# A change to a kernel

A Trainium2 kernel in Tile for eight cores. Each change is traced through the code before it is run; then its result is given, and at the end why.

## The inputs

From the reference program:

~~~python
D_MODEL = 2048
BATCH = 1
SEQ = 512
DEPTH = 1
HEAD_DIM = 64
ATTN_HEADS = 16
ATTN_KV_HEADS = 4
ATTN_GROUP = ATTN_HEADS // ATTN_KV_HEADS
ATTN_WIDTH = ATTN_HEADS * HEAD_DIM
KV_WIDTH = ATTN_KV_HEADS * HEAD_DIM
WINDOW = 128
BLOCK = 128
RWKV_HEADS = 16
RWKV_HEAD_SIZE = 64
RWKV_WIDTH = RWKV_HEADS * RWKV_HEAD_SIZE
DECAY_RANK = 64
ICLR_RANK = 64
VRES_RANK = 32
GATE_RANK = 160
SHIFT_WIDTH = 3 * RWKV_WIDTH + DECAY_RANK + ICLR_RANK + GATE_RANK
FFN_HIDDEN = -(-8 * D_MODEL // (3 * 256)) * 256
IN_SPLITS = (ATTN_WIDTH, KV_WIDTH, KV_WIDTH, SHIFT_WIDTH, D_MODEL, D_MODEL)
N_IN = sum(IN_SPLITS)
NORM_EPS = 1e-5
LNX_EPS = 64e-5
kernel_name = 'hybrid_swa_sink_alibi_rwkv7_gated_swiglu'
_drawn_inputs = setup_float32
def setup_float32(seed: int = 0) -> dict:
    key = jax.random.key(0)
    ks = jax.random.split(key, 32)
    L, D, C = DEPTH, D_MODEL, RWKV_WIDTH
    def nrm(k, shape, scale):
        return jax.random.normal(k, shape, jnp.float32) * scale
    def uni(k, shape, lo, hi):
        return jax.random.uniform(k, shape, jnp.float32, lo, hi)
    return {
        'x': nrm(ks[0], (BATCH, SEQ, D), 1.0),
        'norm_mix': 1.0 + nrm(ks[1], (L, D), 0.02),
        'norm_ffn': 1.0 + nrm(ks[2], (L, D), 0.02),
        'norm_final': 1.0 + nrm(ks[3], (D,), 0.02),
        'w_in': nrm(ks[4], (L, D, N_IN), D ** -0.5),
        'attn_sinks': nrm(ks[5], (L, ATTN_HEADS), 0.5),
        'tshift_mix': uni(ks[6], (L, SHIFT_WIDTH), 0.0, 1.0),
        'decay_up': nrm(ks[7], (L, DECAY_RANK, C), 0.1 * DECAY_RANK ** -0.5),
        'decay_bias': uni(ks[8], (L, C), -5.0, 1.0),
        'iclr_up': nrm(ks[9], (L, ICLR_RANK, C), 0.1 * ICLR_RANK ** -0.5),
        'iclr_bias': nrm(ks[10], (L, C), 0.1),
        'gate_up': nrm(ks[11], (L, GATE_RANK, C), GATE_RANK ** -0.5),
        'k_k': 0.85 + nrm(ks[12], (L, C), 0.05),
        'k_a': 1.0 + nrm(ks[13], (L, C), 0.05),
        'r_k': nrm(ks[14], (L, RWKV_HEADS, RWKV_HEAD_SIZE), 0.1),
        'lnx_w': 1.0 + nrm(ks[15], (L, C), 0.02),
        'lnx_b': nrm(ks[16], (L, C), 0.02),
        'vres_down': nrm(ks[17], (L - 1, D, VRES_RANK), D ** -0.5),
        'vres_mix': uni(ks[18], (L - 1, VRES_RANK), 0.0, 1.0),
        'vres_up': nrm(ks[19], (L - 1, VRES_RANK, C), VRES_RANK ** -0.5),
        'vres_bias': 1.0 + nrm(ks[20], (L - 1, C), 0.1),
        'w_branch_attn': nrm(ks[21], (L, ATTN_WIDTH, D), ATTN_WIDTH ** -0.5),
        'w_branch_rwkv': nrm(ks[22], (L, C, D), C ** -0.5),
        'w_out': nrm(ks[23], (L, D, D), D ** -0.5),
        'ffn_gate': nrm(ks[24], (L, D, FFN_HIDDEN), D ** -0.5),
        'ffn_up': nrm(ks[25], (L, D, FFN_HIDDEN), D ** -0.5),
        'ffn_down': nrm(ks[26], (L, FFN_HIDDEN, D), FFN_HIDDEN ** -0.5),
    }
def setup_float32(seed=0):
    import zlib
    import numpy as np
    out = dict(_drawn_inputs(seed))
    spreads = {}
    factors = {'norm_mix': 4.288,
     'norm_ffn': 13.488,
     'norm_final': 25.405,
     'attn_sinks': 154.244,
     'decay_up': 22.786,
     'iclr_up': 4.41,
     'iclr_bias': 4.307,
     'k_k': 45.403,
     'k_a': 3.442,
     'lnx_w': 64.0,
     'lnx_b': 64.0}
    for name, (base, spread) in spreads.items():
        noise = np.random.default_rng([zlib.crc32(name.encode()), seed]).standard_normal(out[name].shape)
        drawn = base * np.exp(spread * noise) if base else spread * noise
        out[name] = __import__('jax').numpy.asarray(drawn.astype(out[name].dtype))
    for name, factor in factors.items():
        out[name] = (out[name] * factor).astype(out[name].dtype)
    return out
def setup_inputs():
    return {k: jnp.asarray(v).astype(jnp.bfloat16) for k, v in setup_float32(0).items()}
~~~

## The kernel

This version passes the check below. Parts that the changes do not touch are left out, as marked.

~~~python
from collections import deque
from contextlib import ExitStack
import numpy as np
import concourse.bass as bass
import concourse.tile as tile
from concourse import mybir
AF = mybir.ActivationFunctionType
OP = mybir.AluOpType
AX = mybir.AxisListType
BF = mybir.dt.bfloat16
F32 = mybir.dt.float32
I16 = mybir.dt.int16
I32T = mybir.dt.int32
ALL = ("core_a", "core_b", "hbm")
T = 512
D = 2048
RG = [list(range(8))]
CDEC = float(np.exp(-0.5))
SQD = float(np.sqrt(2048.0))
def input_shard_spec():
    col = (None, None, ALL)
    vec = (None, ALL)
    return {
        "decay_up": col, "iclr_up": col, "gate_up": col,
        "decay_bias": vec, "iclr_bias": vec, "k_k": vec, "k_a": vec,
        "lnx_w": vec, "lnx_b": vec, "r_k": (None, ALL, None),
        "attn_sinks": vec,
        "w_branch_attn": col, "w_branch_rwkv": col, "w_out": col,
        "ffn_gate": col, "ffn_up": col, "ffn_down": (None, ALL, None),
    }
# ... lines 31 to 50 left out
    mk = np.concatenate([strict, incl, strict, incl, low0.astype(np.int16), lv[0].astype(np.int16)], axis=1)
# ... lines 52 to 57 left out
def kernel(tc, ins, outs):
    nc = tc.nc
    V, S, G, PE = nc.vector, nc.scalar, nc.gpsimd, nc.tensor
# ... lines 61 to 67 left out
    pid = nc.sync.partition_id()
    pidv = nc.vector.partition_id()
    es = ExitStack()
    with es:
        cst = es.enter_context(tc.sbuf_pool(name="cst", bufs=1))
        sp_ = es.enter_context(tc.sbuf_pool(name="sp_", bufs=1))
        tny = es.enter_context(tc.sbuf_pool(name="tny", bufs=2))
        e1 = ExitStack()
        sbe = e1.enter_context(tc.sbuf_pool(name="sbe", bufs=1))
        sb = e1.enter_context(tc.sbuf_pool(name="sb", bufs=1))
        wk = e1.enter_context(tc.sbuf_pool(name="wk", bufs=2))
# ... lines 79 to 82 left out
        ET = mybir.EngineType
# ... lines 84 to 86 left out
        def mmps(shape=(128, 512), dt=F32):
            return psm.tile(list(shape), dt, name="mm", tag="mm")
        def rwps(shape=(128, 512), dt=F32):
            return psr.tile(list(shape), dt, name="rw", tag="rw")
        def rsqrt(x, n, iters=2):
            y = tny.tile([128, n], F32, name="rq_y%d" % n)
            t_ = tny.tile([128, n], F32, name="rq_t%d" % n)
            V.tensor_scalar(y[:].bitcast(I32T), x[:].bitcast(I32T), -0.5, 1597463007.0, OP.mult, OP.add)
            for _ in range(iters):
                V.scalar_tensor_tensor(t_[:], y[:], -0.5, y[:], OP.mult, OP.mult)
                V.tensor_tensor(t_[:], t_[:], x[:], OP.mult)
                V.scalar_tensor_tensor(y[:], t_[:], 1.5, y[:], OP.add, OP.mult)
            return y
        def rsqrt1(x):
            y = tny.tile([128, 1], F32, name="rq_y1")
            t_ = tny.tile([128, 1], F32, name="rq_t1")
            xh = tny.tile([128, 1], F32, name="rq_h1")
            V.tensor_scalar(y[:].bitcast(I32T), x[:].bitcast(I32T), -0.5, 1597463007.0, OP.mult, OP.add)
            V.tensor_scalar(xh[:], x[:], -0.5, None, OP.mult)
            for _ in range(2):
                V.scalar_tensor_tensor(t_[:], y[:], xh[:], y[:], OP.mult, OP.mult)
                V.scalar_tensor_tensor(y[:], t_[:], 1.5, y[:], OP.add, OP.mult)
            return y
        win = ins["w_in"][0, :, :].rearrange("(k p) n -> p k n", p=128)
        cb = cst.tile([128, cb_np.shape[1]], BF, name="cb")
        hTq = [pj.tile([128, 8, 8, 66], BF, name="hT%d" % i) for i in range(2)]
        w_gb = pj.tile([128, 16, 256], BF, name="w_gb")
        w_ga = pj.tile([128, 16, 256], BF, name="w_ga")
        w_rkv = pj.tile([128, 3, 16, 128], BF, name="w_rkv")
        w_r, w_k, w_v = (w_rkv[:, j, :, :] for j in range(3))
        w_lr = pj.tile([128, 16, 288], BF, name="w_lr", tag="w_lr")
        nc.scalar.dma_start(out=cb[:, 0:128], in_=cb_d[:, 0:128])
        ngr = sb.tile([16, 128], BF, name="ngr")
        nc.scalar.dma_start(out=ngr[:], in_=ins["norm_mix"][0, :].rearrange("(k p) -> k p", p=128))
        x64 = sb.tile([128, 1024], BF, name="x64", tag="ya4")
        for h in range(2):
            nc.sync.dma_start(out=x64[64 * h:64 * h + 64, :], in_=ins["x"][0, bass.ds(pid * 64, 64), h * 1024:(h + 1) * 1024])
        prev = nc.sync.snap(((pid + 7) % 8) * 64 + 63)
        xpr = sb.tile([16, 128], BF, name="xpr")
        nc.sync.dma_start(out=xpr[:], in_=ins["x"][0, bass.ds(prev, 1), :].rearrange("a (k p) -> (a k) p", p=128))
        flag = sb.tile([128, 1], F32, name="flag")
        nc.sync.dma_start(out=flag[:], in_=fl_d[0, bass.ds(pid, 1)].partition_broadcast(128))
        prw = sb.tile([16, 128], BF, name="prw")
        G.memset(prw[:], 0.0)
        ts_ = ins["tshift_mix"]
        f32c = cst.tile([128, f32_np.shape[1]], F32, name="f32c")
        nc.scalar.dma_start(out=f32c[:, 514:578], in_=f32_d[:, 514:578])
        nc.scalar.dma_start(out=prw[3:5, :], in_=ts_[0, 3072:3328].rearrange("(a b) -> a b", a=2))
        nc.scalar.dma_start(out=prw[5:6, 0:32], in_=ts_[0:1, 3328:3360])
        nc.scalar.dma_start(out=w_lr[:], in_=win[:, :, 4608:4896])
        for j in range(3):
            nc.sync.dma_start(out=prw[j:j + 1, :], in_=ts_[0:1, bass.ds(pid * 128 + j * 1024, 128)])
        nc.sync.dma_start(out=prw[13:15, :], in_=ins["norm_ffn"][0, bass.ds(pid * 256, 256)].rearrange("(m p) -> m p", p=128))
        for j, n in ((6, "decay_bias"), (7, "iclr_bias"), (8, "k_k"), (9, "k_a"), (11, "lnx_w"), (12, "lnx_b")):
            G.dma_start(out=prw[j:j + 1, :], in_=ins[n][0:1, :])
        G.dma_start(out=prw[10:11, :], in_=ins["r_k"][0:1, :, :].rearrange("a h n -> a (h n)"))
        nc.sync.dma_start(out=w_k, in_=win[:, :, bass.ds(pid * 128 + 2560, 128)])
        dup_up = cst.tile([128, 128], BF, name="dup_up")
        gup = cst.tile([128, 2, 128], BF, name="gup")
# ... lines 146 to 149 left out
        warm = sb.tile([128, T], BF, name="warm")
        V.memset(warm[:], 0.0)
        RS = sb.tile([128, T], F32, name="RS")
        onef = sb.tile([128, 128], F32, name="onef")
        V.memset(onef[:], 1.0)
        hsq = [sbe.tile([128, 8, 66], BF, name="hs%d" % i) for i in range(2)]
        for i in range(2):
            G.memset(hsq[i][:, :, 65:66], 0.0)
        lrs = sb.tile([128, 3, 65], F32, name="lrs")
        G.memset(lrs[:], 0.0)
        mk = cst.tile([128, 6, 128], I16, name="mk")
        slope = cst.tile([128, 2], F32, name="slope")
        sinkb = cst.tile([128, 2], BF, name="sinkb")
        gf = cst.tile([128, 256], BF, name="gf")
        I = cb[:, 0:128]
        BO = cb[:, 128:256]
        CEN = cb[:, 256:384]
        ONES = cb[:, 384:512]
        DUP = cb[:, 512:640]
        LOW0 = cb[:, 640:768]
        LV = [cb[:, 768 + 128 * l:896 + 128 * l] for l in range(7)]
        ALI = f32c[:, 0:256]
# ... lines 172 to 181 left out
        gmix = cst.tile([128, 8, 2], F32, name="gmix")
# ... lines 183 to 186 left out
        pf = cst.tile([128, 16], F32, name="pf")
        omm = cst.tile([128, 8], F32, name="omm")
        ss2 = cst.tile([128, 2], F32, name="ss2")
        junk = sb.tile([128, 1024], BF, name="junk", tag="ya_all")
        xpv = sb.tile([128, 8, 2], F32, name="xpv")
        S.activation(junk[:], x64[:], AF.Square, accum_out=ss2[:, 0:1])
        RSr = sbe.tile([1, 8, 64], F32, name="RSr")
        lrall = sbe.tile([128, 8, 192], BF, name="lrall")
        parts = [t_[:].rearrange("p r k t -> p r (k t)") for t_ in hTq] + [RSr[:], lrall[:]]
        ex = ExitStack()
        cc = ex.enter_context(tc.collective(replica_groups=RG, shared_outs=parts, sems=4, stream="s0"))
        def exchange(i, src):
            inc = cc.remote_dma_broadcast_einops(parts[i], src, remote_sem=cc.sems[i], repeat="R p f -> S p R f")
            cc.wait_inc(cc.sems[i], inc, acquire=[parts[i]])
        for i in range(2):
            tps = rwps((128, 4, 128), BF)
# ... lines 203 to 212 left out
        def allgather(dst, src, pat="R p f -> S p R f", stream=None):
            with tc.collective(replica_groups=RG, shared_outs=[dst], sems=1, stream=stream) as cc:
                (r,) = cc.sems
                inc = cc.remote_dma_broadcast_einops(dst, src, remote_sem=r, repeat=pat)
                cc.wait_inc(r, inc, acquire=[dst])
        for i in range(2):
            exchange(i, hsq[i][:].rearrange("p k t -> p (k t)"))
        ssb = sbe.tile([128, 2, 128], F32, name="ssb")
# ... lines 221 to 224 left out
        ssi = tny.tile([128, 65], F32, name="ssi")
        V.tensor_scalar(ssi[:], ssp[:], 2048e-5, None, OP.add)
        rsl = rsqrt(ssi, 65)
        exchange(2, rsl[0:1, 1:65])
        lrp = mmps((128, 3, 65))
        for m, (c0, n) in enumerate(((0, 128), (128, 128), (256, 32))):
            for k in range(16):
# ... lines 232 to 240 left out
        lrd = sbe.tile([128, 3, 64], F32, name="lrd")
# ... lines 242 to 244 left out
        lra = sbe.tile([128, 3, 64], BF, name="lra")
        S.activation(lra[0:64, 0, :], lrd[0:64, 0, :], AF.Tanh)
        V.tensor_copy(lra[64:128, 0, :], lrd[64:128, 0, :])
        lrt = sbe.tile([128, 2, 64], F32, name="lrt")
# ... lines 249 to 253 left out
        def hold(t_, *src):
            G.tensor_copy(t_, src[0])
        w_qkv = pj.tile([128, 2, 16, 128], BF, name="w_qkv", tag="w_lr")
        w_q = w_qkv[:, 0, :, :]
        w_kv = w_qkv[:, 1, :, :]
        w_b = sp_.tile([128, 2, 8, 256], BF, name="w_b", tag="w_b")
        w_ba, w_br = w_b[:, 0], w_b[:, 1]
        w_o = sp_.tile([128, 16, 256], BF, name="w_o", tag="w_o")
        xmy = sp_.tile([128, 4, 256], BF, name="xmy")
# ... lines 263 to 282 left out
        SC = []
        for c in range(4):
            t_ = sb.tile([128, 2, 4, 128], BF, name="SC%d" % c)
            G.memset(t_[:, 0, :, :], 0.0)
            SC.append(t_)
        Lp = sb.tile([128, 4, 130], F32, name="Lp", tag="Lp")
        G.memset(Lp[:, :, 0:1], 0.0)
        G.memset(Lp[:, :, 129:130], 0.0)
        MT = [None]
        St = [None]
        for i in range(2):
            t_ = sb.tile([128, 128], BF, name="MT%d" % i)
            G.memset(t_[:], 0.0)
            MT.append(t_)
        for i in range(3):
            t_ = sb.tile([128, 128], BF, name="St%d" % i)
            G.memset(t_[:], 0.0)
            St.append(t_)
        X, XT = [], []
        for g in range(2):
            X.append(wk.tile([128, 4, 128], BF, name="X%d" % g))
            XT.append(wk.tile([128, 4, 128], BF, name="XT%d" % g))
            for t_ in (X[g], XT[g]):
                G.tensor_copy(t_[:], I.unsqueeze(1).broadcast_to([128, 4, 128]))
        RSt = RS[:]
        def hrhs(k):
            return hTq[k // 8][:, :, k % 8, 1:65]
        def proj(w, ps=None, k0=0, k1=16):
            ps = ps or mmps()
            for k in range(k0, k1):
                PE.matmul(ps[:], lhsT=w[:, kact[k], :], rhs=hrhs(k), start=(k == 0), stop=(k == 15))
            return ps
        pend = deque()
        def later(n, lhs, rhs, post):
            hold_ = {}
            def one(k):
                if k == 0:
                    hold_["ps"] = mmps()
                PE.matmul(hold_["ps"][:], lhsT=lhs(k), rhs=rhs(k), start=(k == 0), stop=(k == n - 1))
                if k == n - 1:
                    post(hold_["ps"])
            for k in range(n):
                pend.append(lambda k=k: one(k))
        def fill(n):
            for _ in range(n):
                if pend:
                    pend.popleft()()
        def later_proj(w, c0, post):
            later(16, lambda k: w[:, kact[k], c0:c0 + 128], hrhs, post)
        q_sb = sb.tile([128, T], BF, name="q_sb")
        kv_sb = sb.tile([128, T], BF, name="kv_sb")
        k2 = sb.tile([128, T], BF, name="k2")
        vat = sb.tile([128, 4, 64], BF, name="vat")
        ta = sb.tile([128, 2, T], BF, name="ta")
        tb = sb.tile([128, 2, T], BF, name="tb")
        later_proj(w_q, 0, lambda ps: V.scalar_tensor_tensor(q_sb[:], ps[:], 0.125, RSt, OP.mult, OP.mult))
        def kv_post(ps):
            V.tensor_tensor(kv_sb[:], ps[:], RSt, OP.mult)
        later_proj(w_kv, 0, kv_post)
        def gate_post(t_, m):
            def post(ps):
                pr = wk.tile([128, T + 2], F32, name="pr", tag="pr")
                V.tensor_tensor(pr[:, 0:T], ps[:], RSt, OP.mult)
                S.activation(t_[:, m, :], pr[:, 0:T], AF.Tanh, scale=0.5)
            return post
        for t_, w in ((ta, w_ga), (tb, w_gb)):
            for m in range(2):
                later_proj(w, m * 128, gate_post(t_, m))
        f0 = sb.tile([128, 4], F32, name="f0")
        def shift(ps, j, name):
            o = (sb if name == "v_s" else sbe).tile([128, T], BF, name=name)
            pr = wk.tile([128, T + 2], F32, name="pr", tag="pr")
            V.memset(pr[:, 0:2], 0.0)
            V.tensor_tensor(pr[:, 2:514], ps[:], RSt, OP.mult)
            t_ = wk.tile([128, T], F32, name="sht", tag="sht")
            S.activation(t_[:], pr[:, 2:514], AF.Copy, scale=omm[:, j:j + 1])
            V.scalar_tensor_tensor(o[:], pr[:, 1:513], pf[:, j:j + 1], t_[:], OP.mult, OP.add)
            if j < 2:
                G.tensor_copy(f0[:, j:j + 1], t_[:, 0:1])
            return o
        kps = proj(w_k)
        rsps = mmps()
        PE.matmul(rsps[:], lhsT=onef[0:1, :], rhs=RSr[:].rearrange("p r t -> p (r t)"), start=True, stop=True)
        S.copy(RS[:], rsps[:])
        zp = rwps()
        PE.matmul(zp[:], lhsT=dup_up[0:64, :], rhs=lrv[0:64, :, 0, :], start=True, stop=True)
        ap_ = rwps()
        PE.matmul(ap_[:], lhsT=dup_up[64:128, :], rhs=lrv[64:128, :, 0, :], start=True, stop=True)
        k_s = shift(kps, 1, "k_s")
        sq = sbe.tile([128, T], BF, name="sq")
        S.activation(sq[:], k_s[:], AF.Square, scale=pf[:, 8:9])
        sig = sb.tile([128, T], F32, name="sig", tag="sig")
        S.activation(sig[:], zp[:], AF.Tanh, bias=omm[:, 4:5], scale=0.5)
        a_s = sbe.tile([128, T], BF, name="a_s")
# ... lines 377 to 379 left out
        n8 = rwps((128, 8))
        for c in range(4):
            PE.matmul(n8[:, 2 * c:2 * c + 2], lhsT=sq[:, c * 128:(c + 1) * 128], rhs=BO[:, 0:128:64], start=True, stop=True)
        proj(w_r, rps, 4, 16)
        V.tensor_scalar(sig[:], sig[:], 0.5, 0.5, OP.mult, OP.add)
        for c in range(4):
            V.tensor_tensor_scan(Lp[:, c, 1:129], ONES, sig[:, c * 128:(c + 1) * 128], 0.0, OP.mult, OP.add)
        Lc = sbe.tile([128, 4, 130], F32, name="Lc", tag="Lc")
        V.tensor_tensor(Lc[:], Lp[:], Lp[:, :, 64:65].broadcast_to([128, 4, 130]), OP.subtract)
        Ep = sbe.tile([128, 4, 130], BF, name="Ep")
        En = sbe.tile([128, 4, 130], BF, name="En")
        S.activation(Ep[:], Lc[:], AF.Exp, scale=-CDEC)
        S.activation(En[:], Lc[:], AF.Exp, scale=CDEC)
        nx = tny.tile([128, 8], F32, name="nx")
        V.tensor_scalar(nx[:], n8[:], 1e-24, None, OP.max)
        rn8 = rsqrt(nx, 8)
        rnb = sbe.tile([128, 4, 128], BF, name="rnb")
        V.tensor_copy(rnb[:].rearrange("p c (h d) -> p (c h) d", h=2), rn8[:].unsqueeze(2).broadcast_to([128, 8, 64]))
        nn = rwps()
        for c in range(4):
            PE.matmul(nn[:, c * 128:(c + 1) * 128], lhsT=rnb[:, c, :], rhs=I, start=True, stop=True)
        v4 = lambda t_: t_[:].rearrange("p (c t) -> p c t", c=4)
        V.tensor_scalar(a_s[:], a_s[:], 0.5, 0.5, OP.mult, OP.add)
        km = sbe.tile([128, T], BF, name="km")
        V.tensor_scalar(km[:], a_s[:], pf[:, 9:10], omm[:, 3:4], OP.mult, OP.add)
        V.tensor_tensor(km[:], km[:], k_s[:], OP.mult)
        kt = sbe.tile([128, 4, 128], BF, name="kt")
        V.tensor_tensor(kt[:], v4(km), En[:, :, 1:129], OP.mult)
        kkn = sbe.tile([128, T], BF, name="kkn")
        V.scalar_tensor_tensor(kkn[:], k_s[:], pf[:, 8:9], nn[:], OP.mult, OP.mult)
        be = sbe.tile([128, T], BF, name="be")
        V.tensor_tensor(be[:], kkn[:], a_s[:], OP.mult)
        bt = sbe.tile([128, 4, 128], BF, name="bt")
        V.tensor_tensor(bt[:], v4(be), En[:, :, 1:129], OP.mult)
        AR = sbe.tile([128, 4, 2, 128], BF, name="AR")
        V.scalar_tensor_tensor(AR[:, :, 0, :], v4(kkn), -1.0, Ep[:, :, 0:128], OP.mult, OP.mult)
        r_s = shift(rps, 0, "r_s")
# ... lines 417 to 420 left out
        bias = sb.tile([128, 2, 256], F32, name="bias")
        for h in range(2):
            G.tensor_scalar(bias[:, h, :], ALI, slope[:, h:h + 1], None, OP.mult)
        V.tensor_tensor(AR[:, :, 1, :], v4(r_s), Ep[:, :, 1:129], OP.mult)
        vps = proj(w_v)
        gam = sb.tile([128, 4], F32, name="gam")
        V.tensor_tensor(gam[:, 0:3], Lc[:, 0:3, 128], Lp[:, 1:4, 64], OP.add)
        S.activation(gam[:, 0:3], gam[:, 0:3], AF.Exp, scale=-CDEC)
        gp = rwps()
        PE.matmul(gp[:], lhsT=gup[:, 0, :], rhs=lrv[:, :, 1, :], start=True, stop=False)
        PE.matmul(gp[:], lhsT=gup[0:32, 1, :], rhs=lrv[0:32, :, 2, :], start=False, stop=True)
        g_s = sb.tile([128, T], BF, name="g_s")
        S.copy(g_s[:], gp[:])
        fill(3)
        v_s = shift(vps, 2, "v_s")
        rk = sb.tile([128, T], BF, name="rk")
        def tokmaj(src3, name, eng):
            tp = rwps((128, 4, 128), BF)
            for c in range(4):
                PE.transpose(tp[:, c, :], src3[:, c, :], I)
            o = sb.tile([128, 4, 128], BF, name=name)
            eng(o[:], tp[:])
            return o
        sinkf = sb.tile([128, 2], F32, name="sinkf")
        V.tensor_copy(sinkf[:], sinkb[:])
        ya = sb.tile([128, T], BF, name="ya")
        ya_all = sb.tile([128, 8, T], BF, name="ya_all", tag="ya_all")
        Pms = {}
        def attn_kv():
            kd = mmps()
            PE.matmul(kd[:], lhsT=DUP[0:64, :], rhs=kv_sb[0:64, :], start=True, stop=True)
            S.copy(k2[:], kd[:])
            vtp = mmps((128, 4, 64), BF)
            for b in range(4):
                PE.transpose(vtp[:, b, :], kv_sb[64:128, b * 128:(b + 1) * 128], I[64:128, 64:128])
            S.copy(vat[:], vtp[:])
        def attn_scores(b):
            lo = 0 if b else 128
            sc = wk.tile([128, 2, 256], F32, name="sc")
            for h in range(2):
                hp = slice(64 * h, 64 * h + 64)
                ps = mmps((128, 256))
                PE.matmul(ps[:, lo:256], lhsT=q_sb[hp, b * 128:(b + 1) * 128],
                          rhs=k2[hp, (b - 1) * 128 + lo:(b + 1) * 128], start=True, stop=True)
                V.tensor_tensor(sc[:, h, lo:256], ps[:, lo:256], bias[:, h, lo:256], OP.add)
            mx = tny.tile([128, 2], F32, name="mx")
            V.tensor_reduce(mx[:], sc[:, :, lo:256], AX.X, OP.max)
            V.tensor_tensor(mx[:], mx[:], sinkf[:], OP.max)
            nmx = tny.tile([128, 2], F32, name="nmx")
            V.tensor_scalar(nmx[:], mx[:], -1.0, None, OP.mult)
            den = tny.tile([128, 2], F32, name="den")
            Pm = wk.tile([128, 2, 256], BF, name="Pm")
            for h in range(2):
                S.activation(Pm[:, h, lo:256], sc[:, h, lo:256], AF.Exp, bias=nmx[:, h:h + 1], accum_out=den[:, h:h + 1])
            es_ = tny.tile([128, 2], F32, name="es_")
            V.tensor_tensor(es_[:], nmx[:], sinkf[:], OP.add)
            S.activation(es_[:], es_[:], AF.Exp)
            V.tensor_tensor(den[:], den[:], es_[:], OP.add)
            V.reciprocal(den[:], den[:])
            for h in range(2):
                V.tensor_scalar(Pm[:, h, lo:256], Pm[:, h, lo:256], den[:, h:h + 1], None, OP.mult)
            Pms[b] = Pm
        def attn_pv(b):
            j0 = 0 if b else 1
            Pm = Pms.pop(b)
            tp = mmps((128, 2, 2, 128), BF)
            for h in range(2):
                for j in range(j0, 2):
                    PE.transpose(tp[:, h, j, :], Pm[:, h, j * 128:(j + 1) * 128], I)
            PT = wk.tile([128, 2, 2, 128], BF, name="PT")
            S.copy(PT[:, :, j0:2, :], tp[:, :, j0:2, :])
            fill(4)
            op_ = mmps((128, 128))
            for h in range(2):
                hp = slice(64 * h, 64 * h + 64)
                if b:
                    PE.matmul(op_[hp, :], lhsT=vat[:, b - 1, :], rhs=PT[:, h, 0, :], start=True, stop=False)
                PE.matmul(op_[hp, :], lhsT=vat[:, b, :], rhs=PT[:, h, 1, :], start=(b == 0), stop=True)
            S.copy(ya[:, b * 128:(b + 1) * 128], op_[:])
        ms.close()
        for c in range(4):
            for h in range(2):
# ... lines 503 to 508 left out
                else:
                    o = SC[c][:, h, :, :]
                    S.copy(o, ps[:])
                    G.affine_select(o[:, 0:3:2, :], o[:, 0:3:2, :], pattern=[[0, 2], [1, 128]], base=0,
                                    channel_multiplier=-1, compare_op=OP.is_gt, fill=0.0)
                    G.affine_select(o[:, 1:4:2, :], o[:, 1:4:2, :], pattern=[[0, 2], [1, 128]], base=0,
                                    channel_multiplier=-1, compare_op=OP.is_ge, fill=0.0)
                    fill(2)
        s0 = rwps((1, 2))
        PE.matmul(s0[:], lhsT=f0[:, 3:4], rhs=IND32, start=True, stop=True)
        V.tensor_copy(SC[0][0:1, :, 3, 0], s0[:])
        b4_ = lambda m: m.unsqueeze(1).broadcast_to([128, 4, 128])
        for g in range(2):
            ps = [rwps((128, 2, 128)) for _ in range(2)]
            for h in range(2):
                hp = slice(64 * h, 64 * h + 64)
                for j in range(2):
                    PE.matmul(ps[h][:, j, :], lhsT=AR[hp, 2 * g + j, 0, :], rhs=bt[hp, 2 * g + j, :], start=True, stop=True)
                V.copy_predicated(X[g][:, h:4:2, :], mk[:, 4:5, :].broadcast_to([128, 2, 128]), ps[h][:])
            for j in range(2):
                V.copy_predicated(XT[g][:, 2 * j:2 * j + 2, :], mk[:, 5:6, :].broadcast_to([128, 2, 128]), SC[2 * g + j][:, :, 0, :])
            fill(2)
        NO = {}
        for l in range(1, 7):
            for g in range(2):
                t_ = wk.tile([128, 4, 128], BF, name="NO%d" % g, bufs=3)
                for j in range(2):
                    (V if l == 1 else G).tensor_tensor(t_[:, 2 * j:2 * j + 2, :], SC[2 * g + j][:, :, 0, :], LV[l].unsqueeze(1).broadcast_to([128, 2, 128]), OP.mult)
                NO[l, g] = t_
        btok = tokmaj(bt[:], "btok", S.copy)
        ktok = tokmaj(kt[:], "ktok", S.copy)
        vtok = tokmaj(v4(v_s), "vtok", S.copy)
        AQ = [sb.tile([128, 4, 128], BF, name="AQ%d" % g) for g in range(2)]
        tp = rwps((128, 4, 128), BF)
        for c in range(4):
            PE.transpose(tp[:, c, :], AR[:, c, 0, :], I)
        for g in range(2):
            S.copy(AQ[g][:, :, 0:64], tp[:, 2 * g:2 * g + 2, :].rearrange("p c (h d) -> p (c h) d", h=2))
        for g in range(2):
            ps = rwps((128, 4, 64))
            for j in range(4):
                c, h = 2 * g + j // 2, j % 2
                PE.matmul(ps[:, j, :], lhsT=SC[c][:, h, 2, :], rhs=vtok[:, c, 64 * h:64 * h + 64], start=True, stop=True)
            S.copy(AQ[g][:, :, 64:128], ps[:])
        fill(2)
        for l in range(1, 7):
            T1 = []
            for g in range(2):
# ... lines 557 to 559 left out
                t_ = wk.tile([128, 4, 128], BF, name="T1%d" % g)
# ... lines 561 to 563 left out
            if l == 1:
                fill(len(pend) - 64)
                attn_kv()
                V.scalar_tensor_tensor(rk[:], r_s[:], pf[:, 10:11], km[:], OP.mult, OP.mult)
                bps = rwps()
                PE.matmul(bps[:], lhsT=BO, rhs=rk[:], start=True, stop=True)
                bv = sb.tile([128, T], F32, name="bv", tag="sig")
                V.tensor_tensor(bv[:], bps[:], v_s[:], OP.mult)
                V.tensor_scalar(bv[:], bv[:], pf[:, 12:13], None, OP.add)
            if l >= 2 and l < 6:
                attn_scores(l - 2)
            for g in range(2):
                XTn = wk.tile([128, 4, 128], BF, name="XT%d" % g)
                Xn = wk.tile([128, 4, 128], BF, name="X%d" % g)
# ... lines 578 to 583 left out
                for j in range(4):
                    PE.matmul(ps[:, j, :], lhsT=T1[g][:, j, :], rhs=XT[g][:, j, :], start=True, stop=True)
                (V.tensor_copy if l % 2 else S.copy)(XTn[:], ps[:])
                X[g], XT[g] = Xn, XTn
            if l >= 3:
                attn_pv(l - 3)
            else:
                fill(3)
        PQ = []
        for g in range(2):
# ... lines 594 to 596 left out
            t_ = sb.tile([128, 4, 128], BF, name="PQ%d" % g)
# ... lines 598 to 601 left out
        Gs = sb.tile([128, 3, 64], F32, name="Gs")
# ... lines 603 to 626 left out
        Wt = sb.tile([128, 3, 128], BF, name="Wt")
# ... lines 628 to 636 left out
        yr = sb.tile([128, T], BF, name="yr")
        st = tny.tile([128, 8, 6], F32, name="gn_st")
        mv = tny.tile([128, 8, 2], F32, name="gn_mv")
# ... lines 640 to 653 left out
        ve = tny.tile([128, 8], F32, name="gn_v")
        V.tensor_scalar(ve[:], mv[:, :, 1], 64e-5, None, OP.add)
        yrs = rsqrt(ve, 8)
        nmr = tny.tile([128, 8], F32, name="gn_n")
        V.scalar_tensor_tensor(nmr[:], mv[:, :, 0], -1.0, yrs[:], OP.mult, OP.mult)
        fill(1000)
        xT = sp_.tile([128, 2, T], F32, name="xT")
# ... lines 661 to 665 left out
        ma = sb.tile([128, 2, T], F32, name="ma", tag="ya4")
# ... lines 667 to 671 left out
        for g in range(2):
            yn = wk.tile([128, 4, 64], BF, name="yn")
# ... lines 674 to 683 left out
        for g in range(2):
            cs = slice(g * 256, (g + 1) * 256)
            yb = wk.tile([128, 256], F32, name="yb")
# ... lines 687 to 693 left out
        w_u345 = fw.tile([128, 16, 640], BF, name="w_u345")
        yr_all = [fw.tile([128, 8, 256], BF, name="yr_all%d" % g) for g in range(2)]
        w_u01 = fw.tile([128, 16, 512], BF, name="w_u01")
        w_u2 = fw.tile([128, 16, 256], BF, name="w_u2")
# ... lines 698 to 708 left out
        for g in range(2):
            t_ = sp_.tile([128, 2, 256], BF, name="mg%d" % g)
            gs = slice(g * 256, (g + 1) * 256)
            for m in range(2):
# ... lines 713 to 715 left out
                mb = wk.tile([128, 256], F32, name="mb", tag="sht")
# ... lines 717 to 720 left out
        sb = es.enter_context(tc.sbuf_pool(name="sb2", bufs=1, reuse_waits="tile"))
        wk = es.enter_context(tc.sbuf_pool(name="wk2", bufs=2, reuse_waits="tile"))
        mg_all = []
        for g in range(2):
            t_ = sb.tile([128, 8, 512], BF, name="mg_all%d" % g)
# ... lines 726 to 731 left out
        def wout_mm(g, m, ps, k0, k1):
            for k in range(k0, k1):
                PE.matmul(ps[:], lhsT=w_o[:, k, m * 128:(m + 1) * 128], rhs=mg_all[g][:, k, :], start=(k == 0), stop=(k == 15))
        def wout_post(g, m, ps):
            V.scalar_tensor_tensor(x2s[g][:, m, :], ps[:], 0.5, xT[:, m, g * 256:(g + 1) * 256], OP.mult, OP.add)
            V.tensor_scalar(xgs[g][:, m, :], x2s[g][:, m, :], pf[:, 13 + m:14 + m], None, OP.mult)
            S.activation(x2sq[g][:, m, :], x2s[g][:, m, :], AF.Square)
        def xg_gather(g):
# ... lines 740 to 742 left out
            ssr = sb.tile([1, 256], F32, name="ssr%d" % g)
            S.copy(ssr[:], sp[:])
            xga = sb.tile([128, 8, 512], BF, name="xg_all%d" % g)
            ss_all = sb.tile([8, 256], F32, name="ss_all%d" % g)
# ... lines 747 to 753 left out
        def residual(i):
            tp = rwps((128, 256))
            for m in range(2):
                PE.transpose(tp[:, m * 128:(m + 1) * 128], x2s[i // 2][:, m, (i % 2) * 128:(i % 2 + 1) * 128], I32)
            x2tok = sb.tile([128, 256], F32, name="x2tok%d" % i)
            S.copy(x2tok[:], tp[:])
            x2toks.append(x2tok)
        xgs, x2sq = [], []
        for g in range(2):
            x2s.append(sb.tile([128, 2, 256], F32, name="x2_%d" % g))
            xgs.append(sb.tile([128, 2, 256], BF, name="xg_%d" % g))
            x2sq.append(sb.tile([128, 2, 256], BF, name="x2sq%d" % g))
# ... lines 766 to 769 left out
        ps = mmps((128, 256))
# ... lines 771 to 774 left out
        ps = mmps((128, 256))
# ... lines 776 to 782 left out
        def ffn_scales(g):
            s4 = rwps((128, 2))
            for i in range(2):
                PE.matmul(s4[:, i:i + 1], lhsT=s4sb[g][:, i * 128:(i + 1) * 128], rhs=IND32[0:8, 0:1], start=True, stop=True)
            s4s = tny.tile([128, 2], F32, name="s4s")
            V.tensor_scalar(s4s[:], s4[:], 2048e-5, None, OP.add)
            rs4 = rsqrt(s4s, 2)
            rs4b = sb.tile([128, 2, 128], F32, name="rs4b%d" % g)
            V.tensor_copy(rs4b[:], rs4[:].unsqueeze(2).broadcast_to([128, 2, 128]))
            return rs4b
        def ffn_scales2(g, rs4b):
            sp = rwps((128, 256))
            for i in range(2):
                PE.matmul(sp[:, i * 128:(i + 1) * 128], lhsT=rs4b[:, i, :], rhs=I32, start=True, stop=True)
            rsu = sb.tile([128, 256], F32, name="rsu%d" % g)
            rsg = sb.tile([128, 256], F32, name="rsg%d" % g)
            V.tensor_scalar(rsg[:], sp[:], SQD * 0.5, None, OP.mult)
            V.tensor_scalar(rsu[:], sp[:], SQD, None, OP.mult)
            return rsg, rsu
# ... lines 802 to 806 left out
        wd = sb.tile([128, 6, D], BF, name="wd")
# ... lines 808 to 813 left out
        def glu(hid, sc_, pg, pu, gp_, up_, n, j):
            rsg, rsu = sc_
            g2 = wk.tile([128, 256], F32, name="g2", tag="g2")
            th = wk.tile([128, 256], F32, name="th", tag="th")
            u2 = wk.tile([128, 256], F32, name="u2", tag="u2")
            V.tensor_tensor(g2[0:n, :], pg[gp_, :], rsg[gp_, :], OP.mult)
            S.activation(th[0:n, :], g2[0:n, :], AF.Tanh)
            V.tensor_tensor(u2[0:n, :], pu[up_, :], rsu[up_, :], OP.mult)
            V.scalar_tensor_tensor(g2[0:n, :], th[0:n, :], 1.0, g2[0:n, :], OP.add, OP.mult)
            V.tensor_tensor(hid[0:n, j, :], g2[0:n, :], u2[0:n, :], OP.mult)
        fos = {}
        def down(hid, i, mid=None):
            snd = wk.tile([128, D], BF, name="snd", tag="snd")
# ... lines 827 to 840 left out
            rcv = wk.tile([128, 8, 256], BF, name="rcv", tag="rcv")
# ... lines 842 to 845 left out
        def final_a(i, rcv):
            ps = rwps((128, 256))
            for r in range(8):
                PE.matmul(ps[:], lhsT=I, rhs=rcv[:, r, :], start=(r == 0), stop=(r == 7))
            fj = wk.tile([128, 256], F32, name="fj", tag="u2")
            fs = wk.tile([128, 1], F32, name="fs", tag="fs")
            S.activation(fj[:], ps[:], AF.Square, accum_out=fs[:])
            fos[i] = (ps, fs)
        def final_b(i):
            ps, fs = fos.pop(i)
            ps2 = rwps((128, 1))
            PE.matmul(ps2[:], lhsT=B8, rhs=fs[:], start=True, stop=True)
            fr = wk.tile([128, 1], F32, name="fr", tag="fr")
            V.tensor_scalar(fr[:], ps2[:], 1.0 / 2048, 1e-5, OP.mult, OP.add)
            fr = rsqrt1(fr)
            fo = wk.tile([128, 256], BF, name="fo", tag="fo")
            V.scalar_tensor_tensor(fo[:], ps[:], fr[:], gf[:], OP.mult, OP.mult)
            fa = wk.tile([128, 8, 256], BF, name="fa", tag="fa")
            allgather(fa[:], fo[:], stream="f%d" % (i % 2))
            nc.sync.dma_start(out=outs[0][0, i * 128:(i + 1) * 128, :].rearrange("(r t) (c f) -> (t c) r f", r=8, c=8), in_=fa[:])
        rcvs = []
        for g in range(2):
            xgv = xg_all[g][:].rearrange("p r (m t) -> p (r m) t", m=2)
            hid = sb.tile([128, 6, 256], BF, name="hid%d" % g)
            G.memset(hid[64:128, 5, :], 0.0)
            def gumm(wc):
                ps = mmps((128, 256))
                for k in range(16):
                    PE.matmul(ps[:], lhsT=wc[0][:, k, wc[1]:wc[1] + 128], rhs=xgv[:, k, :], start=(k == 0), stop=(k == 15))
                return ps
# ... lines 876 to 895 left out
~~~

## The check

Each version is built for the chip and then run in the instruction-level simulator with its race detector on. The run must end, and the outputs must be finite and agree with the reference within bounds. A version can fail by a data race, a semaphore race, a deadlock, NaN or inf, wrong values, a read of memory that it has not written, or a refusal by the build. The simulator fills memory that was never written with NaN and refuses most reads of bytes that still belong to an earlier tile. Tile gives a tile its slot at its first write; tiles of one tag take their slots in the order in which the code first writes them, while other ready work may be reordered; a deadlock over slots is found when the kernel is built. The race detector takes semaphore waits and drains, with what follows from them, as order. Queue order serves between TensorE's matmuls and transposes, except in the row-tile case below; on another engine it does not order a compute instruction's write after an earlier compute instruction's read, whatever the distance. It also counts as data races, when nothing orders them, two engines on one PSUM bank and 32-partition quadrant, reads included; two matmuls from different row tiles of one tiling mode into one bank and quadrant; and two Pool instructions in which different Q7 cores both read or both write the same 16 partitions, the cores being counted from each operand's start partition. A wait on an engine's compute instruction covers its earlier compute instructions. Most reads of SBUF or PSUM bytes last written under another tensor's name are refused, padding included.

## Change 1, to the kernel above

~~~diff
--- before.py
+++ after.py
@@ -88,7 +88,7 @@
             return psm.tile(list(shape), dt, name="mm", tag="mm")
         def rwps(shape=(128, 512), dt=F32):
             return psr.tile(list(shape), dt, name="rw", tag="rw")
-        def rsqrt(x, n, iters=2):
+        def rsqrt(x, n, iters=2, V=V):
             y = tny.tile([128, n], F32, name="rq_y%d" % n)
             t_ = tny.tile([128, n], F32, name="rq_t%d" % n)
             V.tensor_scalar(y[:].bitcast(I32T), x[:].bitcast(I32T), -0.5, 1597463007.0, OP.mult, OP.add)
@@ -119,8 +119,7 @@
         ngr = sb.tile([16, 128], BF, name="ngr")
         nc.scalar.dma_start(out=ngr[:], in_=ins["norm_mix"][0, :].rearrange("(k p) -> k p", p=128))
         x64 = sb.tile([128, 1024], BF, name="x64", tag="ya4")
-        for h in range(2):
-            nc.sync.dma_start(out=x64[64 * h:64 * h + 64, :], in_=ins["x"][0, bass.ds(pid * 64, 64), h * 1024:(h + 1) * 1024])
+        nc.sync.dma_start(out=x64[:], in_=ins["x"][0, bass.ds(pid * 64, 64), :].rearrange("t (h f) -> h t f", h=2))
         prev = nc.sync.snap(((pid + 7) % 8) * 64 + 63)
         xpr = sb.tile([16, 128], BF, name="xpr")
         nc.sync.dma_start(out=xpr[:], in_=ins["x"][0, bass.ds(prev, 1), :].rearrange("a (k p) -> (a k) p", p=128))
@@ -130,10 +129,10 @@
         G.memset(prw[:], 0.0)
         ts_ = ins["tshift_mix"]
         f32c = cst.tile([128, f32_np.shape[1]], F32, name="f32c")
+        nc.scalar.dma_start(out=w_lr[:], in_=win[:, :, 4608:4896])
         nc.scalar.dma_start(out=f32c[:, 514:578], in_=f32_d[:, 514:578])
         nc.scalar.dma_start(out=prw[3:5, :], in_=ts_[0, 3072:3328].rearrange("(a b) -> a b", a=2))
         nc.scalar.dma_start(out=prw[5:6, 0:32], in_=ts_[0:1, 3328:3360])
-        nc.scalar.dma_start(out=w_lr[:], in_=win[:, :, 4608:4896])
         for j in range(3):
             nc.sync.dma_start(out=prw[j:j + 1, :], in_=ts_[0:1, bass.ds(pid * 128 + j * 1024, 128)])
         nc.sync.dma_start(out=prw[13:15, :], in_=ins["norm_ffn"][0, bass.ds(pid * 256, 256)].rearrange("(m p) -> m p", p=128))
@@ -150,8 +149,10 @@
         warm = sb.tile([128, T], BF, name="warm")
         V.memset(warm[:], 0.0)
         RS = sb.tile([128, T], F32, name="RS")
-        onef = sb.tile([128, 128], F32, name="onef")
+        onef = sb.tile([128, 1], F32, name="onef")
         V.memset(onef[:], 1.0)
+        half = sb.tile([128, 1], F32, name="half")
+        V.memset(half[:], 0.5)
         hsq = [sbe.tile([128, 8, 66], BF, name="hs%d" % i) for i in range(2)]
         for i in range(2):
             G.memset(hsq[i][:, :, 65:66], 0.0)
@@ -190,9 +191,8 @@
         junk = sb.tile([128, 1024], BF, name="junk", tag="ya_all")
         xpv = sb.tile([128, 8, 2], F32, name="xpv")
         S.activation(junk[:], x64[:], AF.Square, accum_out=ss2[:, 0:1])
-        RSr = sbe.tile([1, 8, 64], F32, name="RSr")
         lrall = sbe.tile([128, 8, 192], BF, name="lrall")
-        parts = [t_[:].rearrange("p r k t -> p r (k t)") for t_ in hTq] + [RSr[:], lrall[:]]
+        parts = [t_[:].rearrange("p r k t -> p r (k t)") for t_ in hTq] + [RS[:].rearrange("p (r t) -> p r t", r=8), lrall[:]]
         ex = ExitStack()
         cc = ex.enter_context(tc.collective(replica_groups=RG, shared_outs=parts, sems=4, stream="s0"))
         def exchange(i, src):
@@ -225,7 +225,7 @@
         ssi = tny.tile([128, 65], F32, name="ssi")
         V.tensor_scalar(ssi[:], ssp[:], 2048e-5, None, OP.add)
         rsl = rsqrt(ssi, 65)
-        exchange(2, rsl[0:1, 1:65])
+        exchange(2, rsl[:, 1:65])
         lrp = mmps((128, 3, 65))
         for m, (c0, n) in enumerate(((0, 128), (128, 128), (256, 32))):
             for k in range(16):
@@ -300,9 +300,9 @@
             St.append(t_)
         X, XT = [], []
         for g in range(2):
-            X.append(wk.tile([128, 4, 128], BF, name="X%d" % g))
+            X.append(None)
             XT.append(wk.tile([128, 4, 128], BF, name="XT%d" % g))
-            for t_ in (X[g], XT[g]):
+            for t_ in (XT[g],):
                 G.tensor_copy(t_[:], I.unsqueeze(1).broadcast_to([128, 4, 128]))
         RSt = RS[:]
         def hrhs(k):
@@ -361,9 +361,6 @@
                 G.tensor_copy(f0[:, j:j + 1], t_[:, 0:1])
             return o
         kps = proj(w_k)
-        rsps = mmps()
-        PE.matmul(rsps[:], lhsT=onef[0:1, :], rhs=RSr[:].rearrange("p r t -> p (r t)"), start=True, stop=True)
-        S.copy(RS[:], rsps[:])
         zp = rwps()
         PE.matmul(zp[:], lhsT=dup_up[0:64, :], rhs=lrv[0:64, :, 0, :], start=True, stop=True)
         ap_ = rwps()
@@ -381,7 +378,15 @@
         for c in range(4):
             PE.matmul(n8[:, 2 * c:2 * c + 2], lhsT=sq[:, c * 128:(c + 1) * 128], rhs=BO[:, 0:128:64], start=True, stop=True)
         proj(w_r, rps, 4, 16)
-        V.tensor_scalar(sig[:], sig[:], 0.5, 0.5, OP.mult, OP.add)
+        S.activation(sig[:], sig[:], AF.Identity, bias=half[:], scale=0.5)
+        S.activation(a_s[:], a_s[:], AF.Identity, bias=half[:], scale=0.5)
+        km = sbe.tile([128, T], BF, name="km")
+        S.activation(km[:], a_s[:], AF.Identity, bias=omm[:, 3:4], scale=pf[:, 9:10])
+        n8s = tny.tile([128, 8], F32, name="n8s")
+        V.tensor_scalar(n8s[:], n8[:], 1e-24, None, OP.max)
+        rn8 = rsqrt(n8s, 8, V=G)
+        rnb = sbe.tile([128, 4, 128], BF, name="rnb")
+        G.tensor_copy(rnb[:].rearrange("p c (h d) -> p (c h) d", h=2), rn8[:].unsqueeze(2).broadcast_to([128, 8, 64]))
         for c in range(4):
             V.tensor_tensor_scan(Lp[:, c, 1:129], ONES, sig[:, c * 128:(c + 1) * 128], 0.0, OP.mult, OP.add)
         Lc = sbe.tile([128, 4, 130], F32, name="Lc", tag="Lc")
@@ -390,21 +395,13 @@
         En = sbe.tile([128, 4, 130], BF, name="En")
         S.activation(Ep[:], Lc[:], AF.Exp, scale=-CDEC)
         S.activation(En[:], Lc[:], AF.Exp, scale=CDEC)
-        nx = tny.tile([128, 8], F32, name="nx")
-        V.tensor_scalar(nx[:], n8[:], 1e-24, None, OP.max)
-        rn8 = rsqrt(nx, 8)
-        rnb = sbe.tile([128, 4, 128], BF, name="rnb")
-        V.tensor_copy(rnb[:].rearrange("p c (h d) -> p (c h) d", h=2), rn8[:].unsqueeze(2).broadcast_to([128, 8, 64]))
         nn = rwps()
         for c in range(4):
             PE.matmul(nn[:, c * 128:(c + 1) * 128], lhsT=rnb[:, c, :], rhs=I, start=True, stop=True)
         v4 = lambda t_: t_[:].rearrange("p (c t) -> p c t", c=4)
-        V.tensor_scalar(a_s[:], a_s[:], 0.5, 0.5, OP.mult, OP.add)
-        km = sbe.tile([128, T], BF, name="km")
-        V.tensor_scalar(km[:], a_s[:], pf[:, 9:10], omm[:, 3:4], OP.mult, OP.add)
-        V.tensor_tensor(km[:], km[:], k_s[:], OP.mult)
+        G.tensor_tensor(km[:], km[:], k_s[:], OP.mult)
         kt = sbe.tile([128, 4, 128], BF, name="kt")
-        V.tensor_tensor(kt[:], v4(km), En[:, :, 1:129], OP.mult)
+        G.tensor_tensor(kt[:], v4(km), En[:, :, 1:129], OP.mult)
         kkn = sbe.tile([128, T], BF, name="kkn")
         V.scalar_tensor_tensor(kkn[:], k_s[:], pf[:, 8:9], nn[:], OP.mult, OP.mult)
         be = sbe.tile([128, T], BF, name="be")
@@ -422,7 +419,7 @@
         for h in range(2):
             G.tensor_scalar(bias[:, h, :], ALI, slope[:, h:h + 1], None, OP.mult)
         V.tensor_tensor(AR[:, :, 1, :], v4(r_s), Ep[:, :, 1:129], OP.mult)
-        vps = proj(w_v)
+        vps = proj(w_v, None, 0, 8)
         gam = sb.tile([128, 4], F32, name="gam")
         V.tensor_tensor(gam[:, 0:3], Lc[:, 0:3, 128], Lp[:, 1:4, 64], OP.add)
         S.activation(gam[:, 0:3], gam[:, 0:3], AF.Exp, scale=-CDEC)
@@ -431,8 +428,6 @@
         PE.matmul(gp[:], lhsT=gup[0:32, 1, :], rhs=lrv[0:32, :, 2, :], start=False, stop=True)
         g_s = sb.tile([128, T], BF, name="g_s")
         S.copy(g_s[:], gp[:])
-        fill(3)
-        v_s = shift(vps, 2, "v_s")
         rk = sb.tile([128, T], BF, name="rk")
         def tokmaj(src3, name, eng):
             tp = rwps((128, 4, 128), BF)
@@ -513,21 +508,20 @@
                                     channel_multiplier=-1, compare_op=OP.is_gt, fill=0.0)
                     G.affine_select(o[:, 1:4:2, :], o[:, 1:4:2, :], pattern=[[0, 2], [1, 128]], base=0,
                                     channel_multiplier=-1, compare_op=OP.is_ge, fill=0.0)
-                    fill(2)
+                    proj(w_v, vps, 8 + 2 * c, 10 + 2 * c)
         s0 = rwps((1, 2))
         PE.matmul(s0[:], lhsT=f0[:, 3:4], rhs=IND32, start=True, stop=True)
         V.tensor_copy(SC[0][0:1, :, 3, 0], s0[:])
         b4_ = lambda m: m.unsqueeze(1).broadcast_to([128, 4, 128])
         for g in range(2):
-            ps = [rwps((128, 2, 128)) for _ in range(2)]
-            for h in range(2):
-                hp = slice(64 * h, 64 * h + 64)
-                for j in range(2):
-                    PE.matmul(ps[h][:, j, :], lhsT=AR[hp, 2 * g + j, 0, :], rhs=bt[hp, 2 * g + j, :], start=True, stop=True)
-                V.copy_predicated(X[g][:, h:4:2, :], mk[:, 4:5, :].broadcast_to([128, 2, 128]), ps[h][:])
             for j in range(2):
                 V.copy_predicated(XT[g][:, 2 * j:2 * j + 2, :], mk[:, 5:6, :].broadcast_to([128, 2, 128]), SC[2 * g + j][:, :, 0, :])
-            fill(2)
+            fill(4)
+            tp = rwps((128, 4, 128), BF)
+            for j in range(4):
+                PE.transpose(tp[:, j, :], XT[g][:, j, :], I)
+            X[g] = wk.tile([128, 4, 128], BF, name="X%d" % g)
+            S.copy(X[g][:], tp[:])
         NO = {}
         for l in range(1, 7):
             for g in range(2):
@@ -535,22 +529,6 @@
                 for j in range(2):
                     (V if l == 1 else G).tensor_tensor(t_[:, 2 * j:2 * j + 2, :], SC[2 * g + j][:, :, 0, :], LV[l].unsqueeze(1).broadcast_to([128, 2, 128]), OP.mult)
                 NO[l, g] = t_
-        btok = tokmaj(bt[:], "btok", S.copy)
-        ktok = tokmaj(kt[:], "ktok", S.copy)
-        vtok = tokmaj(v4(v_s), "vtok", S.copy)
-        AQ = [sb.tile([128, 4, 128], BF, name="AQ%d" % g) for g in range(2)]
-        tp = rwps((128, 4, 128), BF)
-        for c in range(4):
-            PE.transpose(tp[:, c, :], AR[:, c, 0, :], I)
-        for g in range(2):
-            S.copy(AQ[g][:, :, 0:64], tp[:, 2 * g:2 * g + 2, :].rearrange("p c (h d) -> p (c h) d", h=2))
-        for g in range(2):
-            ps = rwps((128, 4, 64))
-            for j in range(4):
-                c, h = 2 * g + j // 2, j % 2
-                PE.matmul(ps[:, j, :], lhsT=SC[c][:, h, 2, :], rhs=vtok[:, c, 64 * h:64 * h + 64], start=True, stop=True)
-            S.copy(AQ[g][:, :, 64:128], ps[:])
-        fill(2)
         for l in range(1, 7):
             T1 = []
             for g in range(2):
@@ -564,12 +542,23 @@
             if l == 1:
                 fill(len(pend) - 64)
                 attn_kv()
-                V.scalar_tensor_tensor(rk[:], r_s[:], pf[:, 10:11], km[:], OP.mult, OP.mult)
-                bps = rwps()
-                PE.matmul(bps[:], lhsT=BO, rhs=rk[:], start=True, stop=True)
-                bv = sb.tile([128, T], F32, name="bv", tag="sig")
-                V.tensor_tensor(bv[:], bps[:], v_s[:], OP.mult)
-                V.tensor_scalar(bv[:], bv[:], pf[:, 12:13], None, OP.add)
+                v_s = shift(vps, 2, "v_s")
+            if l == 2:
+                btok = tokmaj(bt[:], "btok", S.copy)
+                ktok = tokmaj(kt[:], "ktok", S.copy)
+                vtok = tokmaj(v4(v_s), "vtok", S.copy)
+                AQ = [sb.tile([128, 4, 128], BF, name="AQ%d" % g) for g in range(2)]
+                tp = rwps((128, 4, 128), BF)
+                for c in range(4):
+                    PE.transpose(tp[:, c, :], AR[:, c, 0, :], I)
+                for g in range(2):
+                    S.copy(AQ[g][:, :, 0:64], tp[:, 2 * g:2 * g + 2, :].rearrange("p c (h d) -> p (c h) d", h=2))
+                for g in range(2):
+                    ps = rwps((128, 4, 64))
+                    for j in range(4):
+                        c, h = 2 * g + j // 2, j % 2
+                        PE.matmul(ps[:, j, :], lhsT=SC[c][:, h, 2, :], rhs=vtok[:, c, 64 * h:64 * h + 64], start=True, stop=True)
+                    S.copy(AQ[g][:, :, 64:128], ps[:])
             if l >= 2 and l < 6:
                 attn_scores(l - 2)
             for g in range(2):
@@ -585,6 +574,13 @@
                     PE.matmul(ps[:, j, :], lhsT=T1[g][:, j, :], rhs=XT[g][:, j, :], start=True, stop=True)
                 (V.tensor_copy if l % 2 else S.copy)(XTn[:], ps[:])
                 X[g], XT[g] = Xn, XTn
+            if l == 2:
+                V.scalar_tensor_tensor(rk[:], r_s[:], pf[:, 10:11], km[:], OP.mult, OP.mult)
+                bps = rwps()
+                PE.matmul(bps[:], lhsT=BO, rhs=rk[:], start=True, stop=True)
+                bv = sb.tile([128, T], F32, name="bv", tag="sig")
+                V.tensor_tensor(bv[:], bps[:], v_s[:], OP.mult)
+                V.tensor_scalar(bv[:], bv[:], pf[:, 12:13], None, OP.add)
             if l >= 3:
                 attn_pv(l - 3)
             else:
~~~

### Trace

**Step 1. The hunks, in order.**
- `rsqrt` gains `V=V`; tags `rq_y%d`, `rq_t%d` in `tny`.
- `x64`: two loads become one, source view `t (h f) -> h t f`.
- The `w_lr` load moves ahead of three small loads on the scalar queue.
- `onef` shrinks to [128,1]; `half` [128,1] F32 is new.
- `RSr` goes; `parts[2]` becomes `RS` viewed [128,8,64].
- `exchange(2, ...)` sends `rsl[:, 1:65]`.
- `X[g]` starts as None; only `XT[g]` gets the identity.
- The `rsps` matmul and the copy into `RS` go.
- `sig`, `a_s`, `km` affines move to ScalarE; the `rsqrt` of the norms, `rnb`, the `km` product and `kt` move to Pool; `nx` becomes `n8s`.
- `w_v` projection is split: k 0–7 early, 8–15 in the SC loop. `v_s` moves to l=1.
- `X[g]` is now a transpose of `XT[g]`.
- `btok`, `ktok`, `vtok`, `AQ` move to l=2; `rk`, `bv` move to the end of l=2.

**Step 2. `def rsqrt(x, n, iters=2, V=V)`.** Does the default resolve? `V, S, G, PE = nc.vector, ...` runs first in `kernel`, and the default is evaluated at the `def`. Other callers keep VectorE.

**Step 3. The x64 load.** Source element (h,t,f) is at row pid*64+t, column h*1024+f. In order, h=0,t=0..63 fill partitions 0–63 and h=1 fills 64–127: partition 64h+t, as both old loads did. Counts are 2·64·1024 = 128·1024. The shapes differ in rank, [128,1024] against [2,64,1024], and h (step 1024) and t (step 2048) cannot merge. The SBUF side steps partitions in dim 0 only, which is the form the Trainium skill's DMA page asks for. The innermost runs are equal, 1024 elements. By that page's rule k is the largest divisor of 128 and 2, so perhaps 2 engines: slow, not wrong. Whether the builder demands equal rank is not stated, so a small doubt remains.

**Step 4. Scalar queue reorder.** `w_lr`, `f32c`, `prw` are different tiles; the `prw` loads still follow `G.memset(prw[:], 0.0)` in the code. No dependence changes.

**Step 5. `onef` [128,1].** Does a reader need 128 columns? The printed one, `onef[0:1, :]`, is removed. Uses may sit in left-out lines (221–224 build `ssb`); these are not guessed at. `V.memset(half[:], 0.5)` fills all of `half` before both bias reads. Space falls by about 500 bytes here and 2 KiB with `RSr`.

**Step 6. Exchange into RS.** Pattern `R p f -> S p R f`: source [128,64] F32, destination [128,8,64], the same pattern as `hsq` [128,528] into [128,8,528]. Rank r lands in columns 64r..64r+63, token order, as with `RSr`. Does every row of `rsl` hold the sum? `ssi` is [128,65], formed from `ssp[:]` over 128 partitions, and `ssb` is [128,2,128], a width that gives 128 output rows. The matmul itself is left out, but the full-height `rsqrt` supports equal rows: rows written differently would have no other purpose.
Index 3 still means `lrall`, `sems=4` still covers four.

**Step 7. Who orders the reads of RS?** The removed copy carried a wait on `rsps`. Now `cc.wait_inc(cc.sems[i], inc, acquire=[parts[i]])` acquires the RS view, and `shift`'s `V.tensor_tensor(..., ps[:], RSt, ...)` depends on it. No printed write to RS exists besides the exchange, so nothing races. `rq_y65` is allocated once, so the source is not reused while the DMA reads.

**Step 8. ScalarE affines.** `S.activation(sig[:], sig[:], AF.Identity, bias=half[:], scale=0.5)` computes 0.5x+0.5, as before. `km` = pf9·a_s+omm3, with pointer scale and bias, which the Trainium skill's ScalarE page allows. The in-place chain a_s → km is an ordinary tracked dependence. `a_s` is complete before `be` reads it.

**Step 9. Pool norms.** Does Pool touch PSUM? `V.tensor_scalar(n8s[:], n8[:], 1e-24, ...)` reads n8 on VectorE; Pool starts from `n8s` in SBUF. The integer seed: bits·−0.5+1597463007 in fp32, then written as int32, the same arithmetic with the ordinary fp32 path of the GPSIMD page. Then t=−0.5y², t·=x, y=(t+1.5)y twice. `G.scalar_tensor_tensor` is new on Pool; the Trainium skill does not say whether Pool lacks it. All operands start at partition 0, so core k stays on its own 16 partitions, and no cross-core conflict arises. `rnb` is full: 4·2·64 columns.

**Step 10. Pool products.** `km` in place with `k_s`, then `kt` from `v4(km)` and `En[:, :, 1:129]`. `v4` is defined above both. SBUF operands only; `En` is written earlier by ScalarE.

**Step 11. Split w_v accumulation.** `proj(w_v, None, 0, 8)`: k=0 has start, none stops. The SC loop line sits in the `else`. How often does it run? Only `t_[:, 0, :, :]` of SC is memset, and the else does a plain copy of slot h, so the else fits h=1 once per c, though its condition is left out. c=0: 8,9; c=1: 10,11; c=3: 14,15 with stop. Sixteen k, once each. The tile is 2 KiB, a full bank, so other groups' start flags clear other banks only.

**Step 12. Does the long-held `vps` deadlock tag mm?** Printed order: kps, (rps), vps, q, kv, kd, vtp. The shift reading `vps` needs only the stop matmul at c=3, `RS`, and a `pr` slot. `pr` order is k_s, r_s, v_s, then gates, since 64 gate items are still pending at `fill(len(pend) - 64)`. Hence nothing that frees `vps` waits on kd or vtp, beyond reorderable vector work whose own matmuls precede. No cycle follows even with two slots.

**Step 13. Fill counts.** 96 items; printed fills before l=1 now give 8, and `fill(len(pend) - 64)` brings q and kv to completion before `attn_kv` reads `kv_sb`. Closed.

**Step 14. X by transpose.** Old X[t,s] came from AR·bt masked by low0; XT comes from SC slot 0 masked by lv[0]. The masks' contents are in left-out lines, but the recursion uses X and XT as one matrix and its transpose, so the result agrees. For index 2j+h, transpose j' keeps the index. `tp` is 4·128 BF = 1 KiB, one bank; `S.copy(X[g][:], tp[:])` writes all of X before T1 uses it. Slots X0/X1 rotate with bufs=2 as before.

**Step 15. Moved blocks.** `v_s` is written at l=1, read by `vtok` at l=2 and by `bv` after. `btok`, `AQ` first matter after the loop by the printed lines; 557–563 and 594–626 are left out. `AR`, `bt`, `kt`, `r_s`, `km` live in `sbe`, entered under `e1`. `bv` takes tag `sig`, whose last reader is the scan, long before. Reused names `ps`, `tp`, `g` are reassigned before the inner loop.

**Step 16. Weighing.** No certain fault appears. The remaining risks are build refusals: the unequal ranks in the x64 DMA, Pool's `scalar_tensor_tensor`, and unseen readers of `onef`. The riskiest new access is the remote write into RS, closed by `acquire=[parts[i]]`. The forecast is a pass, with H as the next likeliest.

Verdict before the run: it passes the check (chance of passing: 76 in 100).

### Result

The version was refused by the build.

~~~text
ValueError: I-443: Engine Pool is invalid for TensorScalarPtr instruction. Must be DVE. A scalar_tensor_tensor runs only on the Vector engine (DVE), and the compiler refuses the program. Use nc.vector.scalar_tensor_tensor
~~~

## Trying a fix

Steps 9 and 16 named this risk: `rsqrt(n8s, 8, V=G)` issues both `V.scalar_tensor_tensor` lines on Pool, which I-443 reserves for DVE. No other printed call does so. Pool needs tensor_tensor and tensor_scalar forms; branching inside `rsqrt` keeps the move to Pool and leaves VectorE callers unchanged.

~~~diff
--- before.py
+++ after.py
@@ -94,4 +94,10 @@
             V.tensor_scalar(y[:].bitcast(I32T), x[:].bitcast(I32T), -0.5, 1597463007.0, OP.mult, OP.add)
             for _ in range(iters):
+                if V is G:
+                    V.tensor_tensor(t_[:], y[:], y[:], OP.mult)
+                    V.tensor_tensor(t_[:], t_[:], x[:], OP.mult)
+                    V.tensor_scalar(t_[:], t_[:], -0.5, 1.5, OP.mult, OP.add)
+                    V.tensor_tensor(y[:], t_[:], y[:], OP.mult)
+                    continue
                 V.scalar_tensor_tensor(t_[:], y[:], -0.5, y[:], OP.mult, OP.mult)
                 V.tensor_tensor(t_[:], t_[:], x[:], OP.mult)
~~~

The Pool branch computes y·(1.5 − 0.5·x·y²) with plain tensor_tensor and tensor_scalar, so I-443 has no instruction left to name. No tile is added, and every operand starts at partition 0. The refusal may have hidden another fault: the x64 load with unequal ranks, a left-out reader of `onef`, the int32 seed on Pool, or a slot wait on `vps`. None is certain, so a pass is more likely. Chance of passing: 66 in 100.

The patched version passed the check.

The pass confirms that the Newton step on Pool builds in `tensor_tensor` and `tensor_scalar` form and gives values within bounds; the patched version was not run on a chip. The patch cures the fault for the check and keeps the whole change. It costs one more instruction per iteration on Pool, four in place of three. None of the doubts that the forecast listed produced a failure.

## Why change 1 failed

The deciding rule comes from the message: the build accepts a scalar_tensor_tensor on the Vector engine alone. Before the change, `V` inside `rsqrt` was always `nc.vector`, which protected both lines. Two iterations made four such instructions on Pool. The factor −0.5 may be applied after the product with x, since scaling by a power of two does not alter the rounding of ordinary values.

On a chip. The build refuses this version, so no program exists and nothing reaches a chip.

The trace in hindsight. Step 9 reached the deciding instruction and went past it: "`G.scalar_tensor_tensor` is new on Pool". Legality was then left open, and step 16 kept it as one of three remaining risks under a forecast of a pass. Its "No certain fault appears" is what the refusal contradicts. The printed code gave a hint but no proof: every printed scalar_tensor_tensor of the passing kernel is issued on `V`, while Pool gets `tensor_scalar`, `tensor_tensor`, `tensor_copy`, `memset` and `affine_select`.

Step 3's doubt about unequal ranks in the `x64` load, and step 16's about `onef`, are not borne out: the patched version keeps both lines as the change wrote them and passes.

To carry over. When a helper's engine becomes a parameter, list every instruction in its body and check each on the new engine; scalar_tensor_tensor is refused on Pool, while tensor_scalar and tensor_tensor carried the same Newton step there.
